# A change to a kernel

A Trainium2 kernel in Tile for eight cores. Each change is traced through the code before it is run; then its result is given, and at the end why.

## The inputs

From the reference program:

~~~python
D_MODEL = 2048
BATCH = 1
SEQ = 512
DEPTH = 1
GRID_W = 64
MIX_WIDTH = D_MODEL
MLA_HEADS = 8
MLA_NOPE = 128
MLA_ROPE = 64
MLA_V = 128
MLA_Q_RANK = 512
MLA_KV_RANK = 256
ROPE_THETA = 10000.0
NA_HEADS = 8
NA_HEAD_DIM = 128
NA_ROWS_MAX = 8
NA_COLS = 16
D_FF = 4 * D_MODEL
Q_BLOCK = 128
NORM_EPS = 1e-6
MLA_WIDTH = MLA_HEADS * MLA_V
NA_WIDTH = NA_HEADS * NA_HEAD_DIM
MLA_QK = MLA_NOPE + MLA_ROPE
IN_COLS = MLA_Q_RANK + MLA_KV_RANK + MLA_ROPE + 3 * NA_WIDTH
kernel_name = "hybrid_mla_natten_sqrelu_block"
_drawn_inputs = setup_float32
def setup_float32(seed: int = 0) -> dict:
    key = jax.random.key(0)
    ks = jax.random.split(key, 20)
    f32 = jnp.float32
    def nrm(k, shape, scale):
        return jax.random.normal(k, shape, f32) * scale
    def gain(k, n):
        return 1.0 + 0.02 * jax.random.normal(k, (DEPTH, n), f32)
    return {
        "x": jax.random.normal(ks[0], (BATCH, SEQ, D_MODEL), f32),
        "attn_norm_g": gain(ks[1], D_MODEL),
        "w_in": nrm(ks[2], (DEPTH, D_MODEL, IN_COLS), D_MODEL ** -0.5),
        "q_norm_g": gain(ks[3], MLA_Q_RANK),
        "w_uq": nrm(ks[4], (DEPTH, MLA_Q_RANK, MLA_HEADS * MLA_QK), MLA_Q_RANK ** -0.5),
        "kv_norm_g": gain(ks[5], MLA_KV_RANK),
        "w_ukv": nrm(ks[6], (DEPTH, MLA_KV_RANK, MLA_HEADS * (MLA_NOPE + MLA_V)), MLA_KV_RANK ** -0.5),
        "na_rpb": nrm(ks[7], (DEPTH, NA_HEADS, 2 * NA_ROWS_MAX - 1, 2 * NA_COLS - 1), 0.5),
        "mla_out_norm_g": gain(ks[8], MLA_WIDTH),
        "na_out_norm_g": gain(ks[9], NA_WIDTH),
        "w_out": nrm(ks[10], (DEPTH, MIX_WIDTH, D_MODEL), MIX_WIDTH ** -0.5),
        "mlp_norm_g": gain(ks[11], D_MODEL),
        "w_ff1": nrm(ks[12], (DEPTH, D_MODEL, D_FF), D_MODEL ** -0.5),
        "w_ff2": nrm(ks[13], (DEPTH, D_FF, D_MODEL), (1.5 * D_FF) ** -0.5),
        "final_norm_g": 1.0 + 0.02 * jax.random.normal(ks[14], (D_MODEL,), f32),
    }
def setup_float32(seed=0):
    import zlib
    import numpy as np
    out = dict(_drawn_inputs(seed))
    spreads = {}
    factors = {'q_norm_g': 5.861,
     'kv_norm_g': 3.314,
     'mla_out_norm_g': 5.713,
     'na_out_norm_g': 5.424,
     'mlp_norm_g': 4.31,
     'final_norm_g': 2.8}
    for name, (base, spread) in spreads.items():
        noise = np.random.default_rng([zlib.crc32(name.encode()), seed]).standard_normal(out[name].shape)
        drawn = base * np.exp(spread * noise) if base else spread * noise
        out[name] = __import__('jax').numpy.asarray(drawn.astype(out[name].dtype))
    for name, factor in factors.items():
        out[name] = (out[name] * factor).astype(out[name].dtype)
    return out
def setup_inputs():
    return {k: jnp.asarray(v).astype(jnp.bfloat16) for k, v in setup_float32(0).items()}
~~~

## The kernel

This version passes the check below. Parts that the changes do not touch are left out, as marked.

~~~python
import numpy as np
import ml_dtypes
import concourse.bass as bass
from concourse import mybir
BF = mybir.dt.bfloat16
F32 = mybir.dt.float32
ACT = mybir.ActivationFunctionType
ALU = mybir.AluOpType
AX = mybir.AxisListType
ALL = ("core_a", "core_b", "hbm")
EPS = 1e-6
NEG = -1e30
# ... lines 13 to 24 left out
def _constants():
    bf = ml_dtypes.bfloat16
    p = np.arange(128)
    ident = np.eye(128)
    flip = ((p[:, None] // 64 == p[None, :] // 64) & (p[:, None] % 64 + p[None, :] % 64 == 63)) * 1.0
    half = 32
    inv = 10000.0 ** (-np.arange(half, dtype=np.float64) / half)
    ang = inv[:, None] * np.arange(512)[None, :]
    cos64 = np.concatenate([np.cos(ang)] * 2, 0)
    sin64 = np.concatenate([np.sin(ang)] * 2, 0)
    cs = np.concatenate([cos64, sin64], 0)
    cos2 = np.concatenate([cos64, cos64], 0)
    sin2 = np.concatenate([sin64, sin64], 0)
    dup = np.zeros((128, 128))
    rot = np.zeros((128, 128))
    for m in range(128):
        k = m % 64
        dup[k, m] = 1.0
        if k < 32:
            rot[32 + k, m] = -1.0
        else:
            rot[k - 32, m] = 1.0
    u = p % 64
    c = 63 - u
    start = np.clip(c - 8, 0, 48)
    cp = np.arange(64)
    inw = (cp[None, :] >= start[:, None]) & (cp[None, :] < start[:, None] + 16)
    m01 = inw * 1.0
    mneg = np.where(inw, 0.0, NEG)
    sel = np.zeros((128, 64))
    for q in range(128):
        sel[q, q % 16] = 1.0
        sel[q, 48 + q % 16] = 1.0
    grp = (p[:, None] % 16 == p[None, :] % 16) * 1.0
    s2 = np.stack([p < 4, (p >= 4) & (p < 6)], 1) * 1.0
    skv = np.repeat(s2[:, 1:2], 128, 1)
    bfpack = np.concatenate([dup, rot, s2, skv, cs, cos2, sin2, flip, m01, mneg, sel, grp], 1).astype(bf)
    return ident.astype(bf), bfpack
PACK = (("dup", 128), ("rot", 128), ("s2", 2), ("skv", 128), ("cs", 512), ("cos2", 512), ("sin2", 512),
        ("flip", 128), ("m01", 64), ("mneg", 64), ("sel", 64), ("grp", 128))
PACK0 = 386
PACK1 = 1922
def kernel(tc, ins, outs):
    nc = tc.nc
    G = [list(range(8))]
    out = outs[0]
    ident_np, pack_np = _constants()
    ident_d = nc.inline_tensor(ident_np, name="ident_c")
    pack_d = nc.inline_tensor(pack_np, name="pack_c")
    NPK = pack_np.shape[1]
    pid = nc.sync.partition_id()
    pid_v = nc.vector.partition_id()
    pid_g = nc.gpsimd.partition_id()
    rpb_d = nc.dram_tensor("rpb_pad", [1, 576], BF)
    x3 = ins["x"][0].rearrange("(t p) d -> p t d", p=128)
    w_in = ins["w_in"][0]
    from contextlib import ExitStack
    def after(dma, other):
        tc.add_manual_dep(
            dma.ins, other.ins.name, mybir.DependencyInfo(mybir.DependencyClass.Sync, mybir.DependencyReason.DATA), reason="turn"
        )
    with ExitStack() as es:
        per = es.enter_context(tc.sbuf_pool(name="per", bufs=1))
        work = es.enter_context(tc.sbuf_pool(name="work", bufs=2))
        psA = es.enter_context(tc.psum_pool(name="psA", bufs=1))
        psS = es.enter_context(tc.psum_pool(name="psS", bufs=3))
        psT = es.enter_context(tc.psum_pool(name="psT", bufs=1))
        es.enter_context(tc.manual_schedule(engines={mybir.EngineType.PE, mybir.EngineType.SP, mybir.EngineType.Pool}))
        arena = es.enter_context(tc.sbuf_pool(name="arena", bufs=1))
        def at(kb, shape, dt, name):
            return arena.tile(shape, dt, name=name, tag=name, offset=kb * 1024)
        nc.scalar.add_instruction(
            mybir.InstLoadActFuncSet(act_func_set_id=6, name=nc.get_next_instruction_name(), engine=mybir.EngineType.Activation)
        )
        tpp = psT.tile([128, 2, 512], BF, name="tpp")
        turns = [0]
        def turn():
            turns[0] ^= 1
            return tpp[:, turns[0], :]
        ident = per.tile([128, 128], BF, name="ident")
        pack = per.tile([128, NPK], BF, name="pack")
        off = 0
        pk = {}
# ... lines 108 to 119 stand in the diff
        nc.vector.memset(zero[:], 0.0)
        w1 = per.tile([128, 16, 1024], BF, name="w1")
        wo = at(72, [128, 16, 256], BF, "wo")
        lat_all = at(48, [128, 8, 512], BF, "lat_all")
        n_all = [at(56 + 4 * h, [128, 8, 256], BF, f"n_all{h}") for h in range(2)]
        a_all = [at(64 + 4 * h, [128, 8, 256], BF, f"a_all{h}") for h in range(2)]
# ... lines 126 to 132 stand in the diff
        graw2 = per.tile([32, 128], BF, name="graw2")
        gT = per.tile([128, 32], F32, name="gT")
        gcol = per.tile([128, 1], F32, name="gcol")
        g_fin = per.tile([128, 256], BF, name="g_fin")
        wuq = per.tile([128, 4, 256], BF, name="wuq")
        wukv = per.tile([128, 2, 256], BF, name="wukv")
        T2 = per.tile([128, 14, 64], BF, name="T2")
        T2r = per.tile([128, 468], BF, name="T2r")
        rp = per.tile([1, 576], BF, name="rp")
        xTo = per.tile([128, 2, 512], F32, name="xTo")
        xown = per.tile([128, 4, 256], BF, name="xown")
        ss = per.tile([128, 4, 4], F32, name="ss")
        rx = per.tile([128, 4], F32, name="rx")
        rb = per.tile([128, 512], F32, name="rb")
        def inv_rms(dst, src, n, bias=None):
            nc.scalar.activation(dst, src, ACT.Ln, bias=eps[:] if bias is None else bias, scale=1.0 / n)
            nc.scalar.activation(dst, dst, ACT.Exp, scale=-0.5)
        xn = at(0, [128, 4, 2048], BF, "xn")
        xT = at(16, [128, 16, 512], BF, "xT")
        wl = at(32, [128, 16, 128], BF, "wl")
        wqkv = [at(36 + 4 * j, [128, 16, 128], BF, f"wn{j}") for j in range(3)]
        nc.gpsimd.memset(graw2[:], 1.0)
        nc.gpsimd.memset(rp[:], 0.0)
        nc.sync.dma_start(out=ident[:], in_=ident_d[:, :])
        nc.scalar.dma_start(out=graw[:], in_=ins["attn_norm_g"][0].rearrange("(k p) -> k p", p=128))
        nc.gpsimd.dma_start(out=rp[:, 48 : 48 + 465], in_=ins["na_rpb"][0, 0].rearrange("a b -> (a b)").rearrange("(o f) -> o f", o=1))
        for name, lo, hi in (("q_norm_g", 16, 20), ("kv_norm_g", 20, 22), ("mla_out_norm_g", 24, 25), ("na_out_norm_g", 25, 26), ("mlp_norm_g", 26, 28)):
            nc.gpsimd.dma_start(out=graw2[lo:hi, :], in_=ins[name][0].rearrange("(k p) -> k p", p=128))
        nc.gpsimd.dma_start(out=rpb_d[:, :], in_=rp[:])
        def load_in(dst, col, lo, hi):
            return nc.sync.dma_start(
                out=dst[:, lo:hi, :],
                in_=w_in[lo * 128 : hi * 128, bass.ds(pid * 128 + col, 128)].rearrange("(k p) e -> p k e", p=128),
            )
        for c in range(4):
            nc.sync.dma_start(out=xn[:, :, c * 512 : (c + 1) * 512], in_=x3[:, :, c * 512 : (c + 1) * 512])
            load_in(wl, 0, 4 * c, 4 * c + 4)
        uq3 = ins["w_uq"][0].rearrange("(k p) e -> p k e", p=128)
        nc.sync.dma_start(out=wuq[:, :, 0:192], in_=uq3)
        nc.sync.dma_start(out=wukv[:], in_=ins["w_ukv"][0].rearrange("(k p) e -> p k e", p=128))
        nc.sync.dma_start(out=pack[:, 0:PACK0], in_=pack_d[:, 0:PACK0])
        for i in range(2):
            load_in(wqkv[0], 832, 8 * i, 8 * i + 8)
        wps = psS.tile([128, 512], F32, name="wps", tag="S")
        for i in range(9):
            nc.tensor.matmul(wps[:], warm[:, 0:128], warm[:], start=True, stop=True)
        gps = turn()[:, 0:16]
        nc.tensor.transpose(gps, graw[:], ident[0:16, 0:16])
        nc.vector.tensor_copy(gT[:, 0:16], gps)
        zacc = psA.tile([128, 512], F32, name="zacc", tag="A0")
        def latent(k):
            nc.tensor.matmul(zacc[:], wl[:, k, :], xT[:, k, :], start=k == 0, stop=k == 15)
        for c in range(4):
            for t in range(4):
                junk = work.tile([128, 512], BF, name="junk")
                nc.scalar.activation(junk[:], xn[:, t, c * 512 : (c + 1) * 512], ACT.Square, accum_out=ss[:, t, c : c + 1])
            for k in range(4 * c, 4 * c + 4):
                tp = psS.tile([128, 512], BF, name="xtp", tag="S")
                for t in range(4):
                    nc.tensor.transpose(tp[:, t * 128 : (t + 1) * 128], xn[:, t, k * 128 : (k + 1) * 128], ident[:])
                nc.vector.tensor_scalar(xT[:, k, :], tp[:], gT[:, k : k + 1], None, ALU.mult)
                if k >= 2:
                    latent(k - 2)
                if k == 11:
                    gps2 = turn()[:, 0:32]
                    nc.tensor.transpose(gps2, graw2[:], ident[0:32, 0:32])
                    nc.vector.tensor_copy(gT[:, 16:32], gps2[:, 16:32])
                    nc.vector.tensor_copy(gcol[:], gT[:, bass.ds(pid_v + 16, 1)])
        latent(14)
        latent(15)
# ... lines 203 to 210 stand in the diff
        def bcast(dst, src, pat="R p f -> S p R f", rearrange=None):
            sem = next(slots)
            if rearrange is None:
                inc = cc.remote_dma_broadcast_einops(dst[:], src, remote_sem=sem, repeat=pat)
            else:
                inc = cc.remote_dma_broadcast_einops(dst[:], src, remote_sem=sem, rearrange=rearrange)
            trig = cc.last_trigger
# ... lines 218 to 225 stand in the diff
        seq = []
        def load(out_, in_, gate=None, depth=2):
            d = nc.sync.dma_start(out=out_, in_=in_)
            if gate is not None:
                after(d, gate)
            if len(seq) >= depth:
                after(d, seq[-depth])
            seq.append(d)
            return d
        after(nc.sync.dma_start(out=pack[:, PACK0:PACK1], in_=pack_d[:, PACK0:PACK1]), lat_sent)
        for i in range(2):
            load_in(wqkv[1], 832 + 1024, 8 * i, 8 * i + 8)
        nc.sync.dma_start(out=pack[:, PACK1:NPK], in_=pack_d[:, PACK1:NPK])
        for r2_ in range(2):
            base = rpb_d[:, :]
            src = bass.AP(tensor=base.tensor, offset=(1 - r2_) * 31, ap=[[1, 64], [1, 468]])
            nc.sync.dma_start(out=T2r[r2_ * 64 : (r2_ + 1) * 64], in_=src)
        for i in range(2):
            load_in(wqkv[2], 832 + 2048, 8 * i, 8 * i + 8)
        wo3 = ins["w_out"][0].rearrange("(k p) e -> p k e", p=128)
        for i in range(2):
            load(wo[:, 8 * i : 8 * i + 8, :], wo3[:, 8 * i : 8 * i + 8, :])
        load(g_fin[:], bass.AP(tensor=ins["final_norm_g"], offset=0, ap=[[256, 8], [0, 16], [1, 256]]))
        def load_w1(b, gate=None):
            for i in range(2):
                load(
                    w1[:, 8 * i : 8 * i + 8, b * 256 : (b + 1) * 256],
                    ins["w_ff1"][0, i * 1024 : (i + 1) * 1024, b * 256 : (b + 1) * 256].rearrange("(k p) e -> p k e", p=128),
                    gate,
                )
        qT = per.tile([128, 512], BF, name="qT")
        kT = per.tile([128, 512], BF, name="kT")
        nv = per.tile([128, 4, 128], BF, name="nv")
        qacc = psA.tile([128, 512], F32, name="qacc", tag="A1")
# ... lines 260 to 271 stand in the diff
        exq = per.tile([128, 4], F32, name="exq")
# ... lines 273 to 297 stand in the diff
        qr = at(9, [128, 512], BF, "qr")
        kn = at(10, [128, 512], BF, "kn")
        mv = at(11, [128, 4, 128], BF, "mv")
        krope = at(12, [128, 512], BF, "krope")
        k1 = at(32, [128, 512], F32, "k1")
        k2 = at(34, [128, 512], F32, "k2")
        qps = psA.tile([128, 512], F32, name="qps", tag="A2")
        for k in range(4):
            nc.tensor.matmul(qps[:], wuq[:, k, 0:128], lat_all[:, k, :], start=k == 0, stop=k == 3)
        nc.scalar.copy(qn[:], qps[:])
# ... lines 308 to 316 stand in the diff
        nc.tensor.matmul(kr[:], pk["rot"][0:64, :], lat_all[0:64, 6, :], start=True, stop=True)
# ... lines 318 to 337 stand in the diff
                nc.tensor.matmul(vps[:, t * 128 : (t + 1) * 128], lat_all[:, 4 + k, t * 128 : (t + 1) * 128], wukv[:, k, 128:256], start=k == 0, stop=k == 1)
        for t in range(4):
            nc.scalar.activation(mv[:, t, :], vps[:, t * 128 : (t + 1) * 128], ACT.Copy, scale=rq[:, 1, t : t + 1])
        PTm = at(0, [128, 4, 512], BF, "PTm")
        PTn = at(4, [128, 4, 512], BF, "PTn")
        Pt = {}
        def softmax(sps, key, scale=None):
            nm = work.tile([128, 1], F32, name="nm")
            nc.vector.tensor_reduce(nm[:], sps[:], AX.X, ALU.max, negate=True)
            if scale is not None:
                nc.vector.tensor_tensor(nm[:], nm[:], scale, ALU.mult)
            P = work.tile([128, 512], BF, name="P", bufs=3)
            sm = work.tile([128, 1], F32, name="sm")
            if scale is None:
                nc.scalar.activation(P[:], sps[:], ACT.Exp, bias=nm[:], accum_out=sm[:])
            else:
                nc.scalar.activation(P[:], sps[:], ACT.Exp, bias=nm[:], scale=scale, accum_out=sm[:])
            rs = work.tile([128, 1], F32, name="rs")
            nc.vector.reciprocal(rs[:], sm[:])
            nc.vector.tensor_scalar(P[:], P[:], rs[:], None, ALU.mult)
            Pt[key] = P
        def S_m(i):
            sps = psS.tile([128, 512], F32, name="sps", tag="S")
            nc.tensor.matmul(sps[:], qn[:, i * 128 : (i + 1) * 128], kn[:], start=True, stop=False)
            nc.tensor.matmul(sps[:], qr[:, i * 128 : (i + 1) * 128], krope[:], start=False, stop=True)
            softmax(sps, ("m", i), scale=rq[:, 0, i : i + 1])
        def S_n(i):
            sps = psS.tile([128, 512], F32, name="sps", tag="S")
            nc.tensor.matmul(sps[:], pk["flip"], T2[:, 6 - 2 * i : 14 - 2 * i, :].rearrange("p a b -> p (a b)"), start=True, stop=False)
            nc.tensor.matmul(sps[:], qT[:, i * 128 : (i + 1) * 128], kT[:], start=False, stop=True)
            softmax(sps, ("n", i))
        def Tr(kind, i):
            P = Pt.pop((kind, i))
            PT = PTm if kind == "m" else PTn
            tp = turn()
            for k in range(4):
                nc.tensor.transpose(tp[:, k * 128 : (k + 1) * 128], P[:, k * 128 : (k + 1) * 128], ident[:])
            nc.scalar.copy(PT[:, :, i * 128 : (i + 1) * 128], tp.rearrange("p (k q) -> p k q", k=4))
        sqs = {}
        def PV(kind, h, tag):
            v, PT, g, dst = (mv, PTm, gT[:, 24:25], a_all[h]) if kind == "m" else (nv, PTn, gT[:, 25:26], n_all[h])
            ops = psA.tile([128, 256], F32, name=f"{kind}ps", tag=tag)
            for k in range(4):
                nc.tensor.matmul(ops[:], v[:, k, :], PT[:, k, h * 256 : h * 256 + 256], start=k == 0, stop=k == 3)
            oT = per.tile([128, 256], BF, name=f"{kind}T{h}")
            nc.vector.tensor_scalar(oT[:], ops[:], g, None, ALU.mult)
            sq = per.tile([128, 256], BF, name=f"{kind}sq{h}")
            nc.scalar.activation(sq[:], ops[:], ACT.Square)
            sqs[kind, h] = sq
            return bcast(dst, oT[:])
        def Row(kind, h):
            dst = (ass_all if kind == "m" else nss_all)[h]
            sps = psS.tile([128, 256], F32, name="sps", tag="S")
            nc.tensor.matmul(sps[0:1, :], ones[:, 0:1], sqs[kind, h][:], start=True, stop=True)
            row = per.tile([1, 256], BF, name=f"{kind}row{h}")
            nc.vector.tensor_copy(row[:], sps[0:1, :])
            bcast(dst, row[:], "R p f -> S (R p) f")
        def vproj(lo, hi):
# ... lines 396 to 439 stand in the diff
            r = per.tile([128, 256], F32, name=name)
            inv_rms(r[:], bps[:], 1024)
            return r
        def wide(r):
            return r[:].unsqueeze(1).broadcast_to([128, 2, 256])
        def out_a(h, tag):
            psa = psA.tile([128, 2, 256], F32, name="psa", tag=tag)
# ... lines 447 to 452 stand in the diff
            b_ = at(40 + 2 * h, [128, 2, 256], F32, f"bx{h}")
            nc.vector.tensor_tensor(b_[:], t1[:], xTo[:, :, h * 256 : (h + 1) * 256], ALU.add)
            g_ = at(44 + 2 * h, [128, 2, 256], F32, f"gx{h}")
            for m in range(2):
# ... lines 457 to 475 stand in the diff
            nc.vector.tensor_tensor(t1[:], psn[:], wide(rnb), ALU.mult)
            x2b = per.tile([128, 8, 2, 2, 16], BF, name=f"x2b{h}")
            x2q = per.tile([128, 2, 256], BF, name=f"x2q{h}")
            for m in range(2):
                ov = x2b[:, :, m, :, :].rearrange("p s t j -> p t s j")
                r4 = lambda ap: ap.rearrange("p (t s j) -> p t s j", t=2, s=8)
                nc.vector.tensor_tensor(ov, r4(t1[:, m, :]), r4(bx[h][:, m, :]), ALU.add)
# ... lines 483 to 492 stand in the diff
        load_w1(3, x2_sent1)
        own_x2(0, psn0, rnb0)
        own_x2(1, psn1, rnb1)
        w2 = at(0, [128, 8, 2048], BF, "w2")
        w23 = ins["w_ff2"][0].rearrange("(k p) e -> p k e", p=128)
        for c in range(4):
            for i in range(2):
                load(w2[:, 4 * i : 4 * i + 4, c * 512 : (c + 1) * 512], w23[:, 4 * i : 4 * i + 4, c * 512 : (c + 1) * 512])
        hT = at(32, [128, 8, 512], BF, "hT")
        recv = [at(48 + 4 * t, [128, 2048], BF, f"recv{t}") for t in range(4)]
        fin = [at(64 + 4 * t, [128, 8, 256], BF, f"fin{t}") for t in range(4)]
        ff = 0
        def bank(shape):
            nonlocal ff
# ... lines 507 to 514 stand in the diff
                            nc.tensor.matmul(xsp[:, t : t + 1], x2qs[t // 2][:, m, (t % 2) * 128 : (t % 2) * 128 + 128], ones[:, 0:1], start=m == 0, stop=m == 1)
                    xss = per.tile([128, 4], F32, name="xss")
# ... lines 517 to 528 stand in the diff
        nc.vector.reciprocal(r2[:], r2[:])
        x2o = []
        for h in range(2):
            o_ = per.tile([128, 8, 4, 32], BF, name=f"x2o{h}")
            nc.gpsimd.memset(o_[:], 0.0)
            for par in range(2):
                nc.gpsimd.tensor_copy(
                    o_[:, par::2, :, par * 16 : par * 16 + 16],
                    x2r[h][:, par::2, :].rearrange("p r (q j) -> p r q j", j=16),
                )
            x2o.append(o_)
        c2 = tc.collective(replica_groups=G, shared_outs=[r[:] for r in recv] + [f[:] for f in fin], sems=12)
        cc = c2.__enter__()
        s2 = cc.sems
        zt_ = {}
        def residual(t):
            z = psS.tile([128, 256], F32, name="z", tag="S")
            for c in range(4):
                for kk in range(4):
                    nc.tensor.matmul(
                        z[32 * c : 32 * c + 32, (kk % 2) * 128 : (kk % 2) * 128 + 128],
                        x2o[t // 2][:, 2 * c + kk // 2, 2 * (kk % 2) + t % 2, :], ident[:], start=kk == 0, stop=False, skip_group_check=True,
                    )
            zt_[t] = z
        def arrive(t, lo, hi):
            z = zt_[t]
            for half in range(2):
                for c in range(lo, hi):
                    nc.tensor.matmul(
# ... lines 558 to 584 stand in the diff
            lo = 0
            for c in range(4):
                ps = bank([128, 512])
# ... lines 588 to 594 stand in the diff
                if c + 1 in pieces:
                    sl = slice(lo * 512, (c + 1) * 512)
                    sem = s2[2 * t + pieces.index(c + 1)]
# ... lines 598 to 610 stand in the diff
~~~

## The check

Each version is built for the chip and then run in the instruction-level simulator with its race detector on. The run must end, and the outputs must be finite and agree with the reference within bounds. A version can fail by a data race, a semaphore race, a deadlock, NaN or inf, wrong values, a read of memory that it has not written, or a refusal by the build. The simulator fills memory that was never written with NaN and refuses most reads of bytes that still belong to an earlier tile. Tile gives a tile its slot at its first write; tiles of one tag take their slots in the order in which the code first writes them, while other ready work may be reordered; a deadlock over slots is found when the kernel is built.

## Change 1, to the kernel above

~~~diff
--- before.py
+++ after.py
@@ -108,12 +108,10 @@
         for n, wd in PACK:
             pk[n] = pack[:, off : off + wd]
             off += wd
-        warm = per.tile([128, 512], BF, name="warm")
+        warm = at(40, [128, 512], BF, "warm")
         nc.vector.memset(warm[:], 0.0)
         ones = per.tile([128, 128], BF, name="ones")
         nc.vector.memset(ones[:], 1.0)
-        onesf = per.tile([128, 128], F32, name="onesf")
-        nc.vector.memset(onesf[:], 1.0)
         eps = per.tile([128, 1], F32, name="eps")
         nc.vector.memset(eps[:], EPS)
         zero = per.tile([128, 1], F32, name="zero")
@@ -126,7 +124,7 @@
         lss_all = per.tile([8, 512], BF, name="lss_all")
         nss_all = [per.tile([8, 256], BF, name=f"nss_all{h}") for h in range(2)]
         ass_all = [per.tile([8, 256], BF, name=f"ass_all{h}") for h in range(2)]
-        x2T = [per.tile([128, 8, 512], BF, name=f"x2T{h}") for h in range(2)]
+        x2T = [[per.tile([128, 8, 256], BF, name=f"x2T{h}{m}") for m in range(2)] for h in range(2)]
         x2r = [per.tile([128, 8, 64], BF, name=f"x2r{h}") for h in range(2)]
         xss_all = per.tile([128, 8, 4], F32, name="xss_all")
         graw = per.tile([16, 128], BF, name="graw")
@@ -203,8 +201,8 @@
         nc.gpsimd.tensor_copy(xown[:], xn[:, :, bass.ds(pid_g * 256, 256)])
         c1 = tc.collective(
             replica_groups=G,
-            shared_outs=[t[:] for t in (lat_all, lss_all, *n_all, *a_all, *nss_all, *ass_all, *x2T, *x2r, xss_all)],
-            sems=15,
+            shared_outs=[t[:] for t in (lat_all, lss_all, *n_all, *a_all, *nss_all, *ass_all, *x2T[0], *x2T[1], *x2r, xss_all)],
+            sems=17,
         )
         cc = c1.__enter__()
         slots = iter(cc.sems)
@@ -218,8 +216,8 @@
             cc.wait_inc(sem, inc, acquire=[dst[:]])
             return trig
         zl = per.tile([128, 512], BF, name="zl")
-        nc.vector.tensor_scalar(zl[:, 0:256], zacc[:, 0:256], gcol[:], None, ALU.mult)
-        nc.scalar.activation(zl[:, 256:512], zacc[:, 256:512], ACT.Copy, scale=gcol[:])
+        nc.vector.tensor_scalar(zl[:, 0:320], zacc[:, 0:320], gcol[:], None, ALU.mult)
+        nc.scalar.activation(zl[:, 320:512], zacc[:, 320:512], ACT.Copy, scale=gcol[:])
         lat_sent = bcast(lat_all, zl[:])
         zsq = per.tile([128, 512], BF, name="zsq")
         nc.scalar.activation(zsq[:], zacc[:], ACT.Square)
@@ -260,12 +258,13 @@
         def proj(acc, j, lo, hi):
             for k in range(lo, hi):
                 nc.tensor.matmul(acc[:], wqkv[j][:, k, :], xT[:, k, :], start=k == 0, stop=k == 15)
-        proj(qacc, 0, 0, 16)
+        proj(qacc, 0, 0, 5)
         zrp = psS.tile([128, 512], F32, name="zrp", tag="S")
         nc.tensor.matmul(zrp[0:1, :], ones[:, 0:1], zsq[:], start=True, stop=True)
         zrow = per.tile([1, 512], BF, name="zrow")
         nc.vector.tensor_copy(zrow[:], zrp[0:1, :])
         bcast(lss_all, zrow[:], "R p f -> S (R p) f")
+        proj(qacc, 0, 5, 10)
         ms = per.tile([128, 4], F32, name="ms")
         nc.vector.tensor_reduce(ms[:], ss[:], AX.X, ALU.add)
         inv_rms(rx[:], ms[:], 2048)
@@ -273,25 +272,25 @@
         nc.vector.tensor_scalar(exq[:], ms[:], EPS / 2048, EPS * EPS, ALU.mult, ALU.add)
         rps = psS.tile([128, 512], F32, name="rps", tag="S")
         for t in range(4):
-            dg = work.tile([128, 128], F32, name="dg")
-            nc.vector.tensor_scalar(dg[:], ident[:], rx[:, t : t + 1], None, ALU.mult)
-            nc.tensor.matmul(rps[:, t * 128 : (t + 1) * 128], onesf[:], dg[:], start=True, stop=True)
+            hi = work.tile([128, 128], BF, name="dhi", bufs=4)
+            lo = work.tile([128, 128], BF, name="dlo", bufs=4)
+            sl = rps[:, t * 128 : (t + 1) * 128]
+            nc.vector.tensor_scalar(hi[:], ident[:], rx[:, t : t + 1], None, ALU.mult)
+            nc.vector.scalar_tensor_tensor(lo[:], ident[:], rx[:, t : t + 1], hi[:], ALU.mult, ALU.subtract)
+            nc.tensor.matmul(sl, ones[:], hi[:], start=t == 0, stop=False, skip_group_check=True)
+            nc.tensor.matmul(sl, ones[:], lo[:], start=False, stop=t == 3, skip_group_check=True)
         nc.vector.tensor_copy(rb[:], rps[:])
         kvb = psA.tile([128, 512], F32, name="kvb", tag="A0")
         for t in range(4):
             de = work.tile([128, 128], BF, name="de")
             nc.vector.tensor_scalar(de[:], ident[:], exq[:, t : t + 1], 256.0, ALU.mult, ALU.mult)
             nc.tensor.matmul(kvb[:, t * 128 : (t + 1) * 128], ones[:], de[:], start=t == 0, stop=False, skip_group_check=True)
+        proj(qacc, 0, 10, 16)
         nc.vector.scalar_tensor_tensor(qT[:], qacc[:], 128 ** -0.5, rb[:], ALU.mult, ALU.mult)
         cosr = at(13, [128, 512], BF, "cosr")
         sinr = at(14, [128, 512], BF, "sinr")
         nc.vector.tensor_tensor(cosr[:], pk["cos2"], rb[:], ALU.mult)
         nc.vector.tensor_tensor(sinr[:], pk["sin2"], rb[:], ALU.mult)
-        for m in range(2):
-            tp = turn()
-            for t in range(4):
-                nc.tensor.transpose(tp[:, t * 128 : (t + 1) * 128], xown[:, t, m * 128 : (m + 1) * 128], ident[:])
-            nc.scalar.copy(xTo[:, m, :], tp)
         nc.vector.tensor_scalar(wuq[:, :, 192:224], wuq[:, :, 160:192], -1.0, None, ALU.mult)
         nc.vector.tensor_copy(wuq[:, :, 224:256], wuq[:, :, 128:160])
         qn = at(8, [128, 512], BF, "qn")
@@ -308,9 +307,23 @@
         kps = psA.tile([128, 512], F32, name="kps", tag="A3")
         for k in range(2):
             nc.tensor.matmul(kps[:], wukv[:, k, 0:128], lat_all[:, 4 + k, :], start=k == 0, stop=k == 1)
+        nc.tensor.matmul(kvb[:], pk["skv"][0:8, :], lss_all[:], start=False, stop=True, skip_group_check=True)
+        stp = psS.tile([128, 8], F32, name="stp", tag="S")
+        for t in range(4):
+            nc.tensor.matmul(stp[:, 2 * t : 2 * t + 2], lss_all[:, t * 128 : (t + 1) * 128], pk["s2"][0:8, :], start=True, stop=True)
+        rkvb = at(0, [128, 512], F32, "rkvb")
+        inv_rms(rkvb[:], kvb[:], 256, bias=zero[:])
+        nc.vector.tensor_tensor(kn[:], kps[:], rkvb[:], ALU.mult)
         q2ps = psS.tile([128, 512], F32, name="q2ps", tag="S")
         for k in range(4):
             nc.tensor.matmul(q2ps[:], wuq[:, k, 128:256], lat_all[:, k, :], start=k == 0, stop=k == 3)
+        nc.vector.tensor_tensor(qr[:], q2ps[:], pk["cs"], ALU.mult)
+        rq = per.tile([128, 2, 4], F32, name="rq")
+        st3 = stp.rearrange("p (t j) -> p j t", j=2)
+        nc.vector.scalar_tensor_tensor(rq[:, 0, :], st3[:, 0, :], 1.0 / 512, exq[:], ALU.mult, ALU.add)
+        nc.vector.scalar_tensor_tensor(rq[:, 1, :], st3[:, 1, :], 1.0 / 256, exq[:], ALU.mult, ALU.add)
+        inv_rms(rq[:], rq[:], 1, bias=zero[:])
+        nc.vector.tensor_scalar(rq[:, 0, :], rq[:, 0, :], 192 ** -0.5, None, ALU.mult)
         kx = psS.tile([128, 512], F32, name="kx", tag="S")
         nc.tensor.matmul(kx[:], pk["dup"][0:64, :], lat_all[0:64, 6, :], start=True, stop=True)
         kr = psS.tile([128, 512], F32, name="kr", tag="S")
@@ -318,20 +331,6 @@
         nc.vector.tensor_tensor(k1[:], kx[:], cosr[:], ALU.mult)
         nc.vector.tensor_tensor(k2[:], kr[:], sinr[:], ALU.mult)
         nc.gpsimd.tensor_tensor(krope[:], k1[:], k2[:], ALU.add)
-        nc.tensor.matmul(kvb[:], pk["skv"][0:8, :], lss_all[:], start=False, stop=True, skip_group_check=True)
-        stp = psS.tile([128, 8], F32, name="stp", tag="S")
-        for t in range(4):
-            nc.tensor.matmul(stp[:, 2 * t : 2 * t + 2], lss_all[:, t * 128 : (t + 1) * 128], pk["s2"][0:8, :], start=True, stop=True)
-        rkvb = per.tile([128, 512], F32, name="rkvb")
-        inv_rms(rkvb[:], kvb[:], 256, bias=zero[:])
-        nc.vector.tensor_tensor(kn[:], kps[:], rkvb[:], ALU.mult)
-        nc.vector.tensor_tensor(qr[:], q2ps[:], pk["cs"], ALU.mult)
-        rq = per.tile([128, 2, 4], F32, name="rq")
-        st3 = stp.rearrange("p (t j) -> p j t", j=2)
-        nc.vector.scalar_tensor_tensor(rq[:, 0, :], st3[:, 0, :], 1.0 / 512, exq[:], ALU.mult, ALU.add)
-        nc.vector.scalar_tensor_tensor(rq[:, 1, :], st3[:, 1, :], 1.0 / 256, exq[:], ALU.mult, ALU.add)
-        inv_rms(rq[:], rq[:], 1, bias=zero[:])
-        nc.vector.tensor_scalar(rq[:, 0, :], rq[:, 0, :], 192 ** -0.5, None, ALU.mult)
         vps = psA.tile([128, 512], F32, name="vps", tag="A2")
         for t in range(4):
             for k in range(2):
@@ -396,44 +395,6 @@
             for k in range(lo, hi):
                 for t in range(4):
                     nc.tensor.matmul(vacc[:, t * 128 : (t + 1) * 128], xT[:, k, t * 128 : (t + 1) * 128], wqkv[2][:, k, :], start=(k == 0 and t == 0), stop=(k == 15 and t == 3), skip_group_check=True)
-        S_m(0)
-        S_m(1)
-        S_m(2)
-        kacc = psA.tile([128, 512], F32, name="kacc", tag="A1")
-        proj(kacc, 1, 0, 10)
-        Tr("m", 0)
-        S_m(3)
-        Tr("m", 1)
-        proj(kacc, 1, 10, 16)
-        nc.vector.tensor_tensor(kT[:], kacc[:], rb[:], ALU.mult)
-        win = T2r[:]
-        win = bass.AP(tensor=win.tensor, offset=win.offset, ap=[win.ap[0], [31, 14], [1, 64]])
-        nc.gpsimd.tensor_tensor(T2[:], win, pk["mneg"].unsqueeze(1).broadcast_to([128, 14, 64]), ALU.add)
-        PV("m", 0, "A0")
-        Tr("m", 2)
-        vacc = psA.tile([128, 512], F32, name="vacc", tag="A2")
-        vproj(0, 6)
-        Row("m", 0)
-        S_n(0)
-        Tr("m", 3)
-        S_n(1)
-        vproj(6, 10)
-        PV("m", 1, "A3")
-        load_w1(0)
-        S_n(2)
-        vproj(10, 16)
-        for t in range(4):
-            nc.scalar.activation(nv[:, t, :], vacc[:, t * 128 : (t + 1) * 128], ACT.Copy, scale=rx[:, t : t + 1])
-        Tr("n", 0)
-        S_n(3)
-        Tr("n", 1)
-        Row("m", 1)
-        PV("n", 0, "A0")
-        Tr("n", 2)
-        Tr("n", 3)
-        Row("n", 0)
-        load_w1(1)
-        PV("n", 1, "A3")
         def row_rms(rows, name):
             bps = psS.tile([128, 256], F32, name="sps", tag="S")
             nc.tensor.matmul(bps[:], ones[0:8, :], rows[:], start=True, stop=True)
@@ -447,6 +408,8 @@
             for m in range(2):
                 for k in range(8):
                     nc.tensor.matmul(psa[:, m, :], wo[:, k, m * 128 : (m + 1) * 128], a_all[h][:, k, :], start=k == 0, stop=k == 7)
+            return psa
+        def base_x(h, psa):
             rab = row_rms(ass_all[h], f"rab{h}")
             t1 = work.tile([128, 2, 256], F32, name="t1")
             nc.vector.tensor_tensor(t1[:], psa[:], wide(rab), ALU.mult)
@@ -457,19 +420,71 @@
                 nc.vector.tensor_scalar(g_[:, m, :], b_[:, m, :], gT[:, 26 + m : 27 + m], None, ALU.mult)
             return b_, g_
         def out_n(h, tag):
-            psn = psA.tile([128, 2, 256], F32, name="psn", tag=tag)
-            for m in range(2):
-                for k in range(8):
-                    nc.tensor.matmul(psn[:, m, :], wo[:, 8 + k, m * 128 : (m + 1) * 128], n_all[h][:, k, :], start=k == 0, stop=k == 7)
             rnb = row_rms(nss_all[h], f"rnb{h}")
             rng = at(36 + 2 * h, [128, 2, 256], F32, f"rng{h}")
             for m in range(2):
                 nc.vector.tensor_scalar(rng[:, m, :], rnb[:], gT[:, 26 + m : 27 + m], None, ALU.mult)
-            t2 = work.tile([128, 2, 256], F32, name="t1")
+            psn = psA.tile([128, 2, 256], F32, name="psn", tag=tag)
             x2g = per.tile([128, 2, 256], BF, name=f"x2g{h}")
-            nc.vector.tensor_tensor(t2[:], psn[:], rng[:], ALU.mult)
-            nc.vector.tensor_tensor(x2g[:], t2[:], gx[h][:], ALU.add)
-            return psn, rnb, bcast(x2T[h], x2g[:].rearrange("p m f -> p (m f)"))
+            sent = []
+            for m in range(2):
+                for k in range(8):
+                    nc.tensor.matmul(psn[:, m, :], wo[:, 8 + k, m * 128 : (m + 1) * 128], n_all[h][:, k, :], start=k == 0, stop=k == 7)
+                t2 = work.tile([128, 256], F32, name="t2")
+                nc.vector.tensor_tensor(t2[:], psn[:, m, :], rng[:, m, :], ALU.mult)
+                nc.vector.tensor_tensor(x2g[:, m, :], t2[:], gx[h][:, m, :], ALU.add)
+                sent.append(bcast(x2T[h][m], x2g[:, m, :]))
+            return psn, rnb, sent[1]
+        bx, gx = [None] * 2, [None] * 2
+        proj_k = psA.tile([128, 512], F32, name="kacc", tag="A1")
+        proj(proj_k, 1, 0, 8)
+        S_m(0)
+        S_m(1)
+        S_m(2)
+        proj(proj_k, 1, 8, 16)
+        nc.vector.tensor_tensor(kT[:], proj_k[:], rb[:], ALU.mult)
+        win = T2r[:]
+        win = bass.AP(tensor=win.tensor, offset=win.offset, ap=[win.ap[0], [31, 14], [1, 64]])
+        nc.gpsimd.tensor_tensor(T2[:], win, pk["mneg"].unsqueeze(1).broadcast_to([128, 14, 64]), ALU.add)
+        Tr("m", 0)
+        S_m(3)
+        Tr("m", 1)
+        vacc = psA.tile([128, 512], F32, name="vacc", tag="A2")
+        vproj(0, 4)
+        PV("m", 0, "A0")
+        S_n(0)
+        Tr("m", 2)
+        vproj(4, 8)
+        S_n(1)
+        Tr("m", 3)
+        Row("m", 0)
+        vproj(8, 10)
+        PV("m", 1, "A3")
+        load_w1(0)
+        S_n(2)
+        vproj(10, 16)
+        for t in range(4):
+            nc.scalar.activation(nv[:, t, :], vacc[:, t * 128 : (t + 1) * 128], ACT.Copy, scale=rx[:, t : t + 1])
+        Tr("n", 0)
+        S_n(3)
+        Row("m", 1)
+        Tr("n", 1)
+        for m in range(2):
+            tp = turn()
+            for t in range(4):
+                nc.tensor.transpose(tp[:, t * 128 : (t + 1) * 128], xown[:, t, m * 128 : (m + 1) * 128], ident[:])
+            nc.scalar.copy(xTo[:, m, :], tp)
+        PV("n", 0, "A0")
+        psa0 = out_a(0, "A1")
+        Tr("n", 2)
+        Row("n", 0)
+        load_w1(1)
+        Tr("n", 3)
+        PV("n", 1, "A3")
+        bx[0], gx[0] = base_x(0, psa0)
+        psa1 = out_a(1, "A2")
+        Row("n", 1)
+        bx[1], gx[1] = base_x(1, psa1)
         x2qs = []
         def own_x2(h, psn, rnb):
             t1 = work.tile([128, 2, 256], F32, name="t1")
@@ -483,10 +498,6 @@
                 nc.scalar.activation(r4(x2q[:, m, :]), ov, ACT.Square)
             x2qs.append(x2q)
             bcast(x2r[h], x2b[:].rearrange("p s m t j -> p s (m t j)"), rearrange="R p S f -> S p R f")
-        bx, gx = [None] * 2, [None] * 2
-        bx[0], gx[0] = out_a(0, "A1")
-        Row("n", 1)
-        bx[1], gx[1] = out_a(1, "A2")
         psn0, rnb0, x2_sent0 = out_n(0, "A0")
         psn1, rnb1, x2_sent1 = out_n(1, "A3")
         load_w1(2, x2_sent0)
@@ -507,8 +518,23 @@
             ff += 1
             return psA.tile(shape, F32, name="ffp", tag=f"A{ff % 4}")
         for h in range(2):
-            for mt in range(8):
-                if h == 0 and mt == 2:
+            for g in range(2):
+                if g == 0 and h == 0:
+                    pss = [psA.tile([128, 256], F32, name="ffp", tag="A1"), psA.tile([128, 256], F32, name="ffp", tag="A2")]
+                    pss += [psS.tile([128, 256], F32, name="ffs", tag="S") for _ in range(2)]
+                else:
+                    pss = [bank([128, 256]) for _ in range(4)]
+                order = [(q, m) for m in range(2) for q in range(4)] if h == 0 and g == 0 else [(q, m) for q in range(4) for m in range(2)]
+                for q, m in order:
+                    mt = 4 * g + q
+                    ps = pss[q]
+                    for k in range(8):
+                        nc.tensor.matmul(ps[:], w1[:, 2 * k + m, mt * 128 : (mt + 1) * 128], x2T[h][m][:, k, :], start=m == 0 and k == 0, stop=m == 1 and k == 7)
+                    if m == 1:
+                        rl = work.tile([128, 256], F32, name="rl")
+                        nc.scalar.activation(rl[:], ps[:], ACT.Relu)
+                        nc.vector.tensor_tensor(hT[:, mt, h * 256 : (h + 1) * 256], rl[:], rl[:], ALU.mult)
+                if h == 0 and g == 0:
                     xsp = psS.tile([128, 4], F32, name="xsp", tag="S")
                     for t in range(4):
                         for m in range(2):
@@ -517,12 +543,6 @@
                     nc.vector.tensor_copy(xss[:], xsp[:])
                     bcast(xss_all, xss[:])
                     c1.__exit__(None, None, None)
-                ps = bank([128, 256])
-                for k in range(16):
-                    nc.tensor.matmul(ps[:], w1[:, k, mt * 128 : (mt + 1) * 128], x2T[h][:, k // 2, (k % 2) * 256 : (k % 2) * 256 + 256], start=k == 0, stop=k == 15)
-                rl = work.tile([128, 256], F32, name="rl")
-                nc.scalar.activation(rl[:], ps[:], ACT.Relu)
-                nc.vector.tensor_tensor(hT[:, mt, h * 256 : (h + 1) * 256], rl[:], rl[:], ALU.mult)
         r2 = per.tile([128, 4], F32, name="r2")
         nc.vector.tensor_reduce(r2[:], xss_all[:].rearrange("p r t -> p t r"), AX.X, ALU.add)
         nc.vector.tensor_scalar(r2[:], r2[:], 1.0 / 2048, EPS, ALU.mult, ALU.add)
@@ -558,27 +578,29 @@
                         z[32 * c : 32 * c + 32, :], pk["sel"][:, 32 * half : 32 * half + 32],
                         recv[t][:, c * 512 + half * 256 : c * 512 + half * 256 + 256], start=False, stop=half == 1, skip_group_check=True,
                     )
-        def finish(t):
-            z = zt_[t]
+        grpf = per.tile([128, 128], F32, name="grpf")
+        nc.gpsimd.tensor_copy(grpf[:], pk["grp"])
+        def squares(t):
             junk = work.tile([128, 256], BF, name="zjunk")
             zs = work.tile([128, 1], F32, name="zs")
-            nc.scalar.activation(junk[:], z[:], ACT.Square, accum_out=zs[:])
-            zsb = work.tile([128, 1], BF, name="zsb")
-            nc.vector.tensor_copy(zsb[:], zs[:])
+            nc.scalar.activation(junk[:], zt_[t][:], ACT.Square, accum_out=zs[:])
+            return zs
+        def finish(t, zs):
             zt = psS.tile([128, 1], F32, name="zt", tag="S")
-            nc.tensor.matmul(zt[:, 0:1], pk["grp"], zsb[:], start=True, stop=True)
+            nc.tensor.matmul(zt[:, 0:1], grpf[:], zs[:], start=True, stop=True)
             rf = work.tile([128, 1], F32, name="rf")
             inv_rms(rf[:], zt[:, 0:1], 2048)
             o = work.tile([128, 256], BF, name="o")
-            nc.vector.scalar_tensor_tensor(o[:], z[:], rf[:], g_fin[:], ALU.mult, ALU.mult)
+            nc.vector.scalar_tensor_tensor(o[:], zt_[t][:], rf[:], g_fin[:], ALU.mult, ALU.mult)
             return o
         def gather(t, o):
             sem = s2[8 + t]
             inc = cc.remote_dma_broadcast_einops(fin[t][:], o[:], remote_sem=sem, repeat="R (c p) f -> S (R p) c f", sizes={"c": 8})
             cc.wait_inc(sem, inc, acquire=[fin[t][:]])
-            for i in range(2):
-                eng = nc.sync if i == 0 else nc.scalar
-                eng.dma_start(out=out[0, t * 128 + i * 64 : t * 128 + i * 64 + 64, :], in_=fin[t][64 * i : 64 * i + 64].rearrange("p c f -> p (c f)"))
+            engines = [nc.sync] if t < 3 else [nc.sync, nc.scalar]
+            n = 128 // len(engines)
+            for i, eng in enumerate(engines):
+                eng.dma_start(out=out[0, t * 128 + i * n : t * 128 + i * n + n, :], in_=fin[t][n * i : n * i + n].rearrange("p c f -> p (c f)"))
         for t in range(4):
             y = work.tile([128, 2048], BF, name="y")
             pieces = (2, 4) if t < 3 else (3, 4)
@@ -588,7 +610,11 @@
                 for k in range(8):
                     nc.tensor.matmul(ps[:], hT[:, k, t * 128 : (t + 1) * 128], w2[:, k, c * 512 : (c + 1) * 512], start=k == 0, stop=k == 7)
                 sl = slice(c * 512, (c + 1) * 512)
-                if c % 2 == 0:
+                if t == 3 and c == 3:
+                    mid = c * 512 + 288
+                    nc.vector.tensor_scalar(y[:, c * 512 : mid], ps[:, 0:288], r2[:, t : t + 1], None, ALU.mult)
+                    nc.scalar.activation(y[:, mid : c * 512 + 512], ps[:, 288:512], ACT.Copy, scale=r2[:, t : t + 1])
+                elif c % 2 == 0:
                     nc.scalar.activation(y[:, sl], ps[:], ACT.Copy, scale=r2[:, t : t + 1])
                 else:
                     nc.vector.tensor_scalar(y[:, sl], ps[:], r2[:, t : t + 1], None, ALU.mult)
@@ -598,13 +624,13 @@
                     inc = cc.remote_dma_broadcast_einops(recv[t][:, sl], y[:, sl], remote_sem=sem, rearrange="R (S p) f -> S (R p) f")
                     cc.wait_inc(sem, inc, acquire=[recv[t][:, sl]])
                     lo = c + 1
+                if t > 0 and c == 1:
+                    arrive(t - 1, 0, 4)
+                    zs = squares(t - 1)
                 if t > 0 and c == 2:
-                    arrive(t - 1, 0, 4)
-                    o = finish(t - 1)
-                if t > 0 and c == 3:
-                    gather(t - 1, o)
+                    gather(t - 1, finish(t - 1, zs))
             residual(t)
         arrive(3, 0, 3)
         arrive(3, 3, 4)
-        gather(3, finish(3))
+        gather(3, finish(3, squares(3)))
         c2.__exit__(None, None, None)
~~~

### Trace

1. The hunks in order.
 - `warm` moves to the arena at 40 KiB; `onesf` goes.
 - `x2T` becomes four [128,8,256] tiles; `shared_outs` follows; `sems` goes from 15 to 17.
 - The `zl` split moves to column 320.
 - `proj(qacc, ...)` is cut into 0–5, 5–10, 10–16.
 - `rps` is built from bf16 `dhi`/`dlo` (four slots each) with one start.
 - The `xTo` transposes move later; the `kvb`/`stp`/`rkvb`/`kn`/`qr`/`rq` block moves earlier; `rkvb` goes to arena offset 0.
 - The attention order changes; `out_a` is split into `out_a` and `base_x`; `out_n` sends each half `m` separately.
 - The ff1 loop works in groups of four, the first using A1, A2 and two S slots.
 - The tail gets `grpf` in fp32, `squares`/`finish`, a split last `y`, earlier `arrive`, and one output DMA for t<3.

2. `warm` takes 1024 bytes at 40–41 KiB. `wn1` occupies 40–44. `warm` is read only by the nine `wps` matmuls. The first write of `wn1` is `load_in(wqkv[1], ...)`, which the code places after those matmuls, so it waits for the release of `warm`. The memset precedes the matmuls. `onesf` had one reader, the old `rps` matmul, which is gone. Closed.

3. Are 17 semaphores the right count? The broadcasts are `lat_all` 1, `lss_all` 1, `n_all` 2, `a_all` 2, `nss_all` 2, `ass_all` 2, `x2T` 4, `x2r` 2, `xss_all` 1: 17. Each takes `next(slots)` once, so no two sends share one. In c2, `s2[2*t+0..1]` uses 0–7 and `s2[8+t]` uses 8–11, out of 12. Closed.

4. `rps`: t=0 `hi` has start, which clears the bits of the whole bank, and writes columns 0–127; `lo` adds. For t=1, `hi` has start=False on clear bits, so it overwrites, and `lo` adds; t=3 ends with stop. The Trainium skill's PSUM page states exactly this for a single `first_mm` and disjoint columns. `lo` is `ident*rx - hi`, so the sum restores `rx` to about 16 bits. Operands are SBUF tiles starting at partition 0. The names `lo`, `hi` and `sl` rebind at kernel level, but `proj` and `vproj` take theirs as parameters, and the later users assign first. Closed.

5. Splitting `qacc` leaves its group open in A1 while PE writes `zrp`, `rps` (S) and `kvb` (A0). These are other banks, so no start clears A1. `qT` reads only after `proj(qacc, 0, 10, 16)`. `kvb` takes A0 after `zacc`, whose last readers are `zl` and `zsq`; both need only finished matmuls and, for `zl`, `gcol`, written earlier.

6. `rkvb` takes 2 KiB at 0–2, over `xn` (0–16) and later `PTm` (0–4). Every `xn` reader (squares, transposes, the Pool copy to `xown`) comes earlier in the code. `rkvb`'s last read is `kn[:] = kps*rkvb`; `PTm`'s first write is the copy of `Tr("m", 0)`, later. `qn`, `kn` and `cosr` lie at 8–15, disjoint. The moved matmuls use `skv` and `s2`, within the first 386 pack columns already loaded; `cs` lies in the part up to PACK1.

7. Could the moved block deadlock on S with three slots? The order is `stp`, `q2ps`, `kx`, `kr`. `kr` needs one of the slots of `stp`, `q2ps` and `kx`; `stp`'s is freed by the two `rq` operations, and they need only `stp` and `exq`. `lss_all` is awaited earlier on PE, but its send needs only `zrp`, earlier still on every core. No cycle.

8. P slots (three): S_m 0,1,2 fill three; Tr m0 frees one, S_m3 takes it; Tr m1, S_n0; Tr m2, S_n1; Tr m3, S_n2; Tr n0, S_n3. Never four live. Each S tile's Exp therefore finds its P slot freed by an earlier PE instruction.

9. psA tags before ff1: A1 is qacc, kacc, psa0; A2 is qps, vps, vacc, psa1; A0 is zacc, kvb, mps h0, nps h0, psn0; A3 is kps, mps h1, nps h1, psn1. Each predecessor's readers depend only on PE work issued earlier: `psa1` needs the four `nv` copies, `psa0` needs `kT`. PV m0 follows Tr m0/m1, PV m1 follows Tr m2/m3, PV n0 follows Tr n0/n1, PV n1 follows Tr n2/n3. `nv` is filled before PV n0. `psa0` waits for remote `a_all[0]`, sent by every core at PV m0 before it waits. Each Row follows its PV.

10. `xTo` is now written before `PV("n", 0)`; its readers are in `base_x`, later. The two `turn()` halves share one bank, but the tile is tracked as a single tensor with same-bank accesses serialized.

11. `out_n`: the DVE reads `psn[:, 0, :]` before PE writes `psn[:, 1, :]` of the same bank (2 × 256 × 4 = 2048 bytes). Is that a collision? Tile serializes a same-bank pair of two engines within a tensor, so PE waits. That read needs `rng`, and the add after it needs `gx[h]`; their PE work (`row_rms`, `base_x`) is earlier, so no cycle. The m=1 start clears bits, not data, as the PSUM page says; m=0 is already complete, so `own_x2` still reads correct sums. `x2g[:, 0, :]` is sent while the other half is written: disjoint bytes. `rng` at 36–40 covers dead `wn0`; `bx` and `gx` at 40–48 cover `wn1`/`wn2`, whose last readers `proj` and `vproj` are earlier.

12. ff1 index: the old k paired with rank k//2 and half k%2; the new `w1[:, 2*k + m]` meets `x2T[h][m][:, k, :]`. First k=0,m=0 is row 0; middle k=3,m=1 is 7; last k=7,m=1 is 15. Start and stop occur once per bank. In the first group A1/A2 were freed by `base_x`, two S slots hold `ffs` and `xsp` takes the third. `bank` then gives A1, A2, A3, A0; A3 and A0 wait for `own_x2` on the DVE, which depends on nothing later. `c1.__exit__` still follows the last broadcast of c1.

13. Tail: `arrive(t-1)` at c==1 follows `residual(t-1)` and the sends of t-1. `zs` is written before `finish`. S holds z0, zt, then z1: at most three. `grpf` is copied on Pool from the loaded `grp`, and both matmul operands are fp32. The last `y` covers 1536–1824 and 1824–2048; its two readers of one bank are serialized. The DMAs cover rows 0–127 for t<3 and 0–63, 64–127 for t=3.

14. Space per partition: removed are `warm` 1024, `onesf` 512, `rkvb` 2048, `dg` 1024, together 4608 (plus the small `zsb`). Added are `dhi`+`dlo` 2048, `t2` 2048, `grpf` 512, together 4608. No growth; the arena end is unchanged.

15. No fault was found. The riskiest access is the DVE read of `psn` half 0 between the two PE groups in one bank, closed by the tracking of `psn` as one tensor. A residual doubt is the two extra broadcasts' use of descriptors, for which no printed line gives a limit. The forecast is a pass.

Verdict before the run: it passes the check (chance of passing: 86 in 100).

### Result

The version passed the check.

## Why change 1 passed

A near version was refused by the build:

~~~text
ValueError: Not enough space for pool "arena" with 80 kb per partition, max_allocated=0 in MemoryType.SB. There was 77.46875 kb per partition left
Pool allocated at kernel.py:107
~~~

From that version to this one:

~~~diff
--- before.py
+++ after.py
@@ -109,10 +109,8 @@
             pk[n] = pack[:, off : off + wd]
             off += wd
-        warm = per.tile([128, 512], BF, name="warm")
+        warm = at(40, [128, 512], BF, "warm")
         nc.vector.memset(warm[:], 0.0)
         ones = per.tile([128, 128], BF, name="ones")
         nc.vector.memset(ones[:], 1.0)
-        onesf = per.tile([128, 128], F32, name="onesf")
-        nc.vector.memset(onesf[:], 1.0)
         eps = per.tile([128, 1], F32, name="eps")
         nc.vector.memset(eps[:], EPS)
@@ -314,5 +312,5 @@
         for t in range(4):
             nc.tensor.matmul(stp[:, 2 * t : 2 * t + 2], lss_all[:, t * 128 : (t + 1) * 128], pk["s2"][0:8, :], start=True, stop=True)
-        rkvb = per.tile([128, 512], F32, name="rkvb")
+        rkvb = at(0, [128, 512], F32, "rkvb")
         inv_rms(rkvb[:], kvb[:], 256, bias=zero[:])
         nc.vector.tensor_tensor(kn[:], kps[:], rkvb[:], ALU.mult)
~~~

It holds on SBUF space. The arena needs 80 KiB: `wo` starts at 72 with 16 × 256 × 2 = 8192 bytes, and the fourth `fin` tile ends at 80 too. The near version was refused with 77.46875 KiB left, 2592 bytes short.

The lines that differ take 3584 bytes out of `per`: `warm` 1024, `onesf` 512, `rkvb` 2048. By that sum 80.96875 KiB remain, 992 bytes more than the arena needs. Over the whole change the growth (`dhi`, `dlo`, `t2`, `grpf`: 4608 bytes) is met by these three and the old `dg` (1024).

The overlays are sound. `warm` at 40–41 KiB is read only by the `wps` matmuls, which stand before `load_in(wqkv[1], ...)` first writes `wn1` there. `rkvb` at 0–2 KiB comes after every `xn` reader, and its last read, `nc.vector.tensor_tensor(kn[:], kps[:], rkvb[:], ALU.mult)`, stands before `PTm`'s first write in `Tr("m", 0)`. `onesf` lost its only reader when `rps` moved to `ones`.

The rule, that a pool must fit in what the others leave, comes from the message.

The trace in hindsight. The forecast was right. Step 14 decided it: 4608 bytes out and 4608 in agree on recount, and steps 2 and 6 close the two overlays. Step 14 weighed growth alone and so did not show that about 992 bytes are spare; step 15 named the `psn` bank as the riskiest access, where the near version broke on space. The pass settles the doubt about the extra broadcasts for the simulator only; on the chip it is not run.

To carry over. When a change adds buffers to a pool beside a fixed-size arena, sum bytes added and removed, and for each tile moved into the arena check that the old tenant's last reader and the next tenant's first write lie on either side of its life.
